# A change to a kernel

A Trainium2 kernel in raw Bass. Each change is traced through the code before it is run; then its result is given, and at the end why.

## The inputs

From the reference program:

~~~python
D_MODEL = 1024
BATCH = 1
SEQ = 128
DEPTH = 2
DEC_BATCH = 1
DEC_SEQ = 256
PAST_LEN = 128
GRID_W = 64
EPS = 1e-6
NEG_BIG = -1e30
ATTN_QBLK = 128
A_HEADS = 4
A_DIM = 32
ROPE_BASE = 10000.0
B_HEADS = 4
B_DK = 64
B_DV = 64
B_CHUNK = 32
C_HEADS = 4
C_DIM = 64
NA_WIN_H = 8
NA_WIN_W = 16
NA_QW = 16
NA_KW = NA_QW + NA_WIN_W
D_GROUPS = 4
D_GROUP_DIM = 64
A_W = A_HEADS * 2 * A_DIM
B_KW = B_HEADS * B_DK
B_VW = B_HEADS * B_DV
C_W = C_HEADS * C_DIM
D_W = D_GROUPS * D_GROUP_DIM
MIX_W = A_W + B_VW + C_W + D_W
PROJ_SPLITS = (A_W, A_W, A_W, B_KW, B_KW, B_KW, B_VW, B_VW, C_W, C_W, C_W, D_W)
PROJ_W = 3 * A_W + 3 * B_KW + 2 * B_VW + 3 * C_W + D_W
N_EXPERTS = 16
N_GROUPS = 4
TOP_K = 2
D_EXPERT = 512
kernel_name = "hybrid_dit_prefix_step"
_drawn_inputs = setup_inputs
def setup_inputs(seed: int = 0) -> dict:
    key = jax.random.key(seed)
    ks = jax.random.split(key, 26)
    f32 = jnp.float32
    nrm = lambda k, shape, s: jax.random.normal(k, shape, f32) * s
    return {
        "x_prompt": nrm(ks[0], (BATCH, SEQ, D_MODEL), 1.0),
        "x_sample": nrm(ks[1], (DEC_BATCH, DEC_SEQ, D_MODEL), 1.0),
        "cache_diff_k": nrm(ks[2], (DEC_BATCH, DEPTH, A_HEADS, PAST_LEN, 2 * A_DIM), 1.0),
        "cache_diff_v": nrm(ks[3], (DEC_BATCH, DEPTH, A_HEADS, PAST_LEN, 2 * A_DIM), 1.0),
        "cache_na_k": nrm(ks[4], (DEC_BATCH, DEPTH, C_HEADS, PAST_LEN, C_DIM), 1.0),
        "cache_na_v": nrm(ks[5], (DEC_BATCH, DEPTH, C_HEADS, PAST_LEN, C_DIM), 1.0),
        "state_hgrn": nrm(ks[6], (DEC_BATCH, DEPTH, 2, B_HEADS, B_DK, B_DV), 0.5),
        "c": nrm(ks[7], (DEC_BATCH, D_MODEL), 1.0),
        "c_ctx": nrm(ks[8], (D_MODEL,), 1.0),
        "norm1_g": 1.0 + nrm(ks[9], (DEPTH, D_MODEL), 0.05),
        "norm2_g": 1.0 + nrm(ks[10], (DEPTH, D_MODEL), 0.05),
        "ada_w": nrm(ks[11], (DEPTH, D_MODEL, 6 * D_MODEL), 0.5 * D_MODEL ** -0.5),
        "ada_b": nrm(ks[12], (DEPTH, 6 * D_MODEL), 0.02),
        "w_in": nrm(ks[13], (DEPTH, D_MODEL, PROJ_W), D_MODEL ** -0.5),
        "w_out": nrm(ks[14], (DEPTH, MIX_W, D_MODEL), MIX_W ** -0.5),
        "diff_lambda": nrm(ks[15], (DEPTH, 4, A_DIM), 0.1),
        "diff_subln_g": 1.0 + nrm(ks[16], (DEPTH, 2 * A_DIM), 0.05),
        "hgrn_lb_logits": nrm(ks[17], (DEPTH, 2, B_KW), 0.5),
        "hgrn_norm_g": 1.0 + nrm(ks[18], (DEPTH, B_DV), 0.05),
        "na_rpb": nrm(ks[19], (DEPTH, C_HEADS, 2 * NA_WIN_H - 1, 2 * NA_WIN_W - 1), 0.5),
        "router_w": nrm(ks[20], (D_MODEL, N_EXPERTS), D_MODEL ** -0.5),
        "router_b": nrm(ks[21], (N_EXPERTS,), 0.01),
        "moe_w_gate": nrm(ks[22], (DEPTH, N_EXPERTS, D_MODEL, D_EXPERT), D_MODEL ** -0.5),
        "moe_w_up": nrm(ks[23], (DEPTH, N_EXPERTS, D_MODEL, D_EXPERT), D_MODEL ** -0.5),
        "moe_w_down": nrm(ks[24], (DEPTH, N_EXPERTS, D_EXPERT, D_MODEL), D_EXPERT ** -0.5),
        "final_norm_g": 1.0 + nrm(ks[25], (D_MODEL,), 0.05),
    }
def setup_inputs(seed=0):
    import zlib
    import numpy as np
    out = dict(_drawn_inputs(seed))
    spreads = {}
    factors = {'state_hgrn': 8.0, 'hgrn_norm_g': 4.049}
    for name, (base, spread) in spreads.items():
        noise = np.random.default_rng([zlib.crc32(name.encode()), seed]).standard_normal(out[name].shape)
        drawn = base * np.exp(spread * noise) if base else spread * noise
        out[name] = __import__('jax').numpy.asarray(drawn.astype(out[name].dtype))
    for name, factor in factors.items():
        out[name] = (out[name] * factor).astype(out[name].dtype)
    return out
~~~

## The kernel

This version passes the check below. Parts that the changes do not touch are left out, as marked.

~~~python
import math
from contextlib import ExitStack
import numpy as np
import concourse.bass as bass
from concourse import mybir
F32 = mybir.dt.float32
U32 = mybir.dt.uint32
ALU = mybir.AluOpType
ACT = mybir.ActivationFunctionType
AX = mybir.AxisListType.X
P = 128
D = 1024
KC = D // P
L = 2
NT = 3
T = NT * P
# ... lines 17 to 20 left out
NE = 16
FE = 512
FC = FE // P
BANKS = 8
# ... lines 25 to 37 left out
EXP_PER_BODY = 4
CAP = 96
SMALL = 64
FIXED = 2
CAPS = [CAP, CAP, SMALL, CAP] + [SMALL, CAP, SMALL, CAP] * 2 + [SMALL] * 4
RANKS = NE - FIXED
NLARGE = CAPS[FIXED:].count(CAP)
RANK_OF = [CAPS[FIXED:at].count(CAPS[at]) + (0 if CAPS[at] == CAP else NLARGE) for at in range(FIXED, NE)]
MAXOV = 9
QT = 32
NOWHERE = 1 << 20
EMPTY = 1024
EJOBS = ["xt0", "xt1", "zt", "a", "dn0", "dn1", "u"]
NBODY = NE // EXP_PER_BODY
LATE = 2
assert sorted(RANK_OF) == list(range(RANKS)) and RANK_OF[-LATE:] == list(range(RANKS - LATE, RANKS))
LARGE_ONLY = ("u", "dn1")
def uses_before(kind, e):
    if kind == "small":
        return sum(c == SMALL for c in CAPS[:e])
    return sum(c == CAP for c in CAPS[:e]) if kind in LARGE_ONLY else e
def use_of(kind, i, es):
    if isinstance(i, int):
        return uses_before(kind, i * EXP_PER_BODY + es)
    per_body = uses_before(kind, 2 * EXP_PER_BODY) - uses_before(kind, EXP_PER_BODY)
    return i * per_body + (uses_before(kind, EXP_PER_BODY + es) - per_body)
def cap_of(i, es):
    return CAPS[i * EXP_PER_BODY + es] if isinstance(i, int) else CAPS[EXP_PER_BODY + es]
# ... lines 66 to 109 left out
    kind = what[0]
    if kind in ("cq", "ck", "cvdu"):
# ... lines 112 to 151 left out
        for job in layer_jobs(l):
# ... lines 153 to 160 left out
        for b, kind in enumerate(EJOBS):
# ... lines 162 to 166 left out
        for n_cm, kind in enumerate(("xt0", "xt1", "a", "u", "zt", "dn0")):
# ... lines 168 to 171 left out
def hybrid_step(nc, x_prompt, x_sample, cache_diff_k, cache_diff_v, cache_na_k, cache_na_v, state_hgrn, ada_w, ada_b,
# ... lines 173 to 176 left out
    with ExitStack() as ctx:
        def sb(name, shape, dt=F32):
            return ctx.enter_context(nc.sbuf_tensor(name, shape, dt))
        def sem(name):
            return ctx.enter_context(nc.semaphore(name))
# ... lines 182 to 184 left out
        gate = sb("gate", [P, 2, D])
        big = sb("big", [P, 7168])
        dbuf = sb("dbuf", [P, 2 * DCOLS])
        bbuf = sb("bbuf", [P, 3852])
# ... lines 189 to 200 left out
        lst = sb("lst", [P, NE, 4], U32)
        lsto = sb("lsto", [P, 4], U32)
# ... lines 203 to 208 left out
        ps = ctx.enter_context(nc.psum_tensor("ps", [P, BANKS, 512], F32))
        def carve(buf, at, *shape):
            names = "abcde"[:len(shape)]
            v = buf[:, at:at + int(np.prod(shape))]
            if len(shape) == 1:
                return v
            return v.rearrange(f"p ({' '.join(names)}) -> p {' '.join(names)}", **dict(zip(names, shape)))
# ... lines 216 to 225 left out
        cqT = carve(big, NT * PTOK, HP, T)
        ckT = carve(big, NT * PTOK + HP * T, HP, 4 * P)
        xn = carve(big, 0, NT, D)
        htok = carve(big, 0, NT, D)
        xov = carve(big, 0, D)
        ybuf = carve(big, NT * D, 2, D)
        sS = carve(big, NT * D + 2 * D, FE)
        zb = carve(big, NT * D + 2 * D + FE, FE)
        sU = carve(big, NT * D + 2 * D + 2 * FE, FE)
# ... lines 235 to 237 left out
            return v.rearrange("p (q c) -> p q c", c=FC)
        def hidden_half(t, b):
            return htok[:, t, :].rearrange("p (k q a) -> p q k a", k=KC, q=KC)[:, 4 * b:4 * b + 4]
        def by_row(v):
            return v.rearrange("p (q a k) -> p q k a", q=4, k=KC)
# ... lines 243 to 248 stand in the diff
        C2 = carve(bbuf, 3 * HP * T, HP, NT, 258)
        inplace = carve(bbuf, 20 * P, 2 * NT, CAP)
        record = carve(bbuf, 20 * P + 2 * NT * CAP, 2 * NT, 3, NE)
        moved_lists = carve(bbuf, 0, RANKS, 3, RANKS)
        lists = carve(bbuf, 3 * RANKS * RANKS, 3 * NE)
        picked = carve(bbuf, 3 * RANKS * RANKS + 3 * NE, RANKS, 3)
# ... lines 255 to 277 left out
        rows = rtmp[:, :]
# ... lines 279 to 329 left out
        def rtr(*shape):
            v = carve(attT[:, :, :].rearrange("p a b -> p (a b)"), rtr_at[0], *shape)
            rtr_at[0] += int(np.prod(shape))
            return v
# ... lines 334 to 337 left out
        logit, score, selv = rtr(NT, NE), rtr(NT, NE), rtr(NT, NE)
        eqv, oh1, oh2, rest, slotc = (rtr(NT * 4, 4) for _ in range(5))
        both, tmp3 = strided(oh1, 0, [NT * NE, 2], [NE, NT], [1, NE]), rtr(2, NT, NE)
        slotf = rtr(NT, 2)
        place6, kept = rtr(2 * NT), rtr(2 * NT)
        tokf = rtr(NT)
        posn, selm = rtr(NT, NE), rtr(NT, NE)
        cnt, novv, pin, pexc, ex2 = (rtr(NE) for _ in range(5))
        above_at = rtr_at[0]
        above = rtr(RANKS, RANKS)
        perm_at = rtr_at[0]
        perm = rtr(RANKS, RANKS)
        mat, mat2 = (carve(attT[:, :, :].rearrange("p a b -> p (a b)"), at, MAXOV, NE) for at in (above_at, perm_at))
        key, erank, over, order, is_late = rtr(RANKS), rtr(NE), rtr(NE), rtr(RANKS), rtr(NE)
        oeid, orow = rtr(MAXOV), rtr(MAXOV)
        m1, m2, gsc, gsel = (rtr(NT * 4) for _ in range(4))
# ... lines 354 to 359 stand in the diff
        d_x, d_const, d_par, d_row, d_out = (sem(n) for n in ("x_landed", "consts_landed", "params_landed", "rows_landed", "outputs_stored"))
        d_st, d_y = sem("scan_states_stored"), sem("y_stored")
        d_tabs, d_nk = sem("masks_and_records_landed"), sem("new_keys_stored")
# ... lines 363 to 378 stand in the diff
        skew = nc.dram_tensor("skew_rows", (L * H * RPB_H, GRID_W, RPER), F32, kind="Internal").ap()
        d_cache, d_state, d_bias, d_fin = (sem(n) for n in ("cache_landed", "state_landed", "bias_landed", "final_gain_landed"))
        ch_dve, ch_act, ch_pool = (sem(n) for n in ("vector_step", "scalar_step", "pool_step"))
        s_expc, s_sc, s_lbl, s_lbe = (sem(n) for n in ("exp_c_ready", "silu_c_ready", "init_exponents_ready", "init_exps_ready"))
        s_ss, s_xn = (sem(n) for n in ("sumsq_ready", "xnorm_ready"))
        s_mod, s_e, s_f, s_lf = (sem(n) for n in ("modulation_ready", "exp_z_ready", "forget_ready", "log_forget_ready"))
        s_diff, s_dec, s_X = (sem(n) for n in ("exponents_ready", "decays_ready", "operands_ready"))
        s_rope, s_bias, s_mx, s_pr, s_w = (sem(n) for n in ("rope_done", "bias_masked", "neg_max_ready", "c_latent_probs_ready", "weights_ready"))
        s_pss, s_psd, s_post = (sem(n) for n in ("sub_meansq_ready", "sub_deviations_ready", "subnorm_ready"))
        s_rows, s_half, s_up = sem("modulation_blocks_read"), sem("up_halves_copied"), sem("up_halves_added")
        s_yh = sem("result_halves_copied")
        s_diag, s_sq, s_rstd = sem("gate_diagonals_ready"), sem("head_squares_ready"), sem("head_rstd_ready")
        s_x, s_rl, s_re, s_y = (sem(n) for n in ("residual_done", "logits_ready", "router_exp_ready", "result_ready"))
        def bank(job, i=0):
            b, nth = place[job]
            return b, nth + i
        def begin(pe, job, i=0):
# ... lines 396 to 401 left out
        def ready(eng, job, i=0):
            b, nth = bank(job, i)
            eng.wait_ge(full[b], nth)
            return ps[:, b, :]
        def moved(eng, job, i=0):
            b, nth = bank(job, i)
            eng.wait_ge(free[b], nth)
        def release(eng, ins, job, i=0):
            b, nth = bank(job, i)
            ins.then_inc(free[b], 1)
            eng.wait_ge(free[b], nth)
# ... lines 413 to 418 left out
        def block_read(sp, blk):
            if blk[0] == "ada":
                sp.wait_ge(s_rows, MOD_ORDER.index(blk[1:]) + 1)
# ... lines 422 to 443 left out
        def product_of(l, i, es):
            kind = "u" if cap_of(i, es) == CAP else "a"
            return (kind, l), use_of(kind, i, es)
        def queue_place(kind, e):
            return next(q for q in range(3 * NE) if queued(q) == (kind, e))
        def exponents(eng, step, l, u):
            t, hp = UNITS[u]
            c2, out = C2[:, hp, t, :], dec[u % 2]
            for n, m in enumerate(LEVELS):
# ... lines 453 to 455 left out
                step(eng.tensor_tensor(strided(out, n * 2 * P + P + m, [-P, 2], [M, nb], [1, m]), right, ref, ALU.subtract))
                step(eng.tensor_tensor(strided(out, n * 2 * P, [P, 2], [M, nb], [1, m]), ref, left, ALU.subtract))
            at = NLEV * 2 * P
            step(eng.tensor_copy(out[:, at:at + P], c2[:, 1:129]))
            step(eng.tensor_copy(out[:, at + 3 * P:at + 4 * P], c2[:, 129:257]))
            step(eng.tensor_scalar(out[:, at + P:at + 2 * P], c2[:, 129:257], -1.0, c2[:, 257:258], ALU.mult, ALU.add))
# ... lines 462 to 469 stand in the diff
        def stored(eng, l, i, c):
            n = 16 * ((NE - LATE) // 2 * l + c // 2)
            if isinstance(i, int):
                if n + 16 * (EXP_PER_BODY // 2) * i > 0:
                    eng.wait_ge(d_sc[c % 2], n + 16 * (EXP_PER_BODY // 2) * i)
            else:
                eng.wait_ge(d_sc[c % 2], i * (16 * (EXP_PER_BODY // 2)) + n)
        block = ctx.enter_context(nc.Block())
        @block.sync
        def _(sp):
            sp.dma_start(par[:, :], params).then_inc(d_par, 16)
            def overflow_weights(l):
                o_ = ov[l]
                sp.wait_ge(s_nov, l + 1)
                n_ov = sp.value_load(ovt[0:1, 0:1], min_val=0, max_val=MAXOV)
                with sp.If(n_ov > 0):
                    for q in range(3, ESLOTS):
                        blk = ("expert", l, q)
                        sp.wait_ge(landed[SLOT_OF[blk]], 16 * NTH[blk])
                    sp.wait_ge(o_["table_ready"], 1)
                    with sp.Fori(0, n_ov) as r:
# ... lines 491 to 495 left out
                        sp.wait_ge(o_["tensor"], 4 * r + 4)
                        sp.sem_inc(sync_passed, 1)
# ... lines 498 to 500 left out
            def expert_block(l, j, landed_):
                kind_, e_ = queued(j)
                view, kc = {"a": (moe_w_gate, KC), "u": (moe_w_up, KC), "dn1": (moe_w_down, FC)}[kind_]
                if e_ >= FIXED:
                    if (l, e_) not in held:
                        if e_ == FIXED:
                            sp.wait_ge(s_order, l + 1)
# ... lines 508 to 511 left out
            for l in range(L):
                for i_n, blk in enumerate(ISSUE[l]):
# ... lines 514 to 522 left out
                    elif kind == "expert":
                        if j == HELD[l]:
                            sp.wait_ge(d_g[0], 16 * (NE // 2 * l + 1))
                        if j < ESLOTS and n >= SLOTS - 1:
                            if n == SLOTS + 1:
                                ready(sp, ("wo", l, 1, NT - 1))
                            else:
                                ready(sp, ("ao", l, len(ATT) - 1))
                                ready(sp, ("bo", l, NT - 1))
# ... lines 532 to 534 left out
                    else:
                        src = (w_in if kind == "win" else w_out)[l, :, j * 512:(j + 1) * 512]
                        sp.dma_start(slot_of(n).rearrange("p (k n) -> p k n", k=KC),
                                     src.rearrange("(k p) n -> p k n", p=P)).then_inc(landed[n], 16)
                moved(sp, ("lst", l))
                sp.wait_ge(s_late, l + 1)
                for s in range(2):
                    for b in range(2):
                        moved(sp, ("gbc", l, 1, s, b))
                for b in range(2):
# ... lines 545 to 551 stand in the diff
            sp.wait_ge(d_y, 16 * NT)
            sp.wait_ge(d_out, 16 * 3 * L)
            sp.wait_ge(d_nk, 16 * L)
        @block.gpsimd
        def _(pool):
            n_pool = [0]
            def step(ins):
                n_pool[0] += 1
                ins.then_inc(ch_pool, 1)
                pool.wait_ge(ch_pool, n_pool[0])
# ... lines 562 to 572 left out
            for l in range(L):
# ... lines 574 to 603 left out
                if l == 0:
                    for rows_, src in ((yrow[0:2 * P], x_prompt[0]), (yrow[2 * P:2 * T], x_sample[0])):
                        pool.dma_start(rows_.rearrange("(p k) d -> p k d", k=2),
                                       src.unsqueeze(1).broadcast_to([src.shape[0], 2, D])).then_inc(d_init, 16)
# ... lines 608 to 661 left out
                def gather(e):
                    cap = CAPS[e]
# ... lines 664 to 671 left out
                with pool.If(n_ov > 0):
                    pool.dma_start(table.rearrange("(p r) w -> p (r w)", p=P), slots0[:, 0:4 * NE * NT]).then_inc(o_["table_cleared"], 16)
                    pool.wait_ge(o_["table_cleared"], 16)
                    pool.wait_ge(o_["slots_ready"], 1)
                    for t in range(NT):
                        for k in range(2):
                            pool.indirect_dma_start(table, bass.IndirectOffsetOnAxis(slotu[:, t, k:k + 1], 0), pay[:, t, k, :],
                                                    None).then_inc(o_["slots_scattered"], 16)
                    pool.wait_ge(o_["slots_scattered"], 16 * 2 * NT)
                    pool.wait_ge(o_["table_ready"], 1)
                    with pool.Fori(0, n_ov) as r:
                        row = pool.value_load(ovt[0:1, bass.ds(r + (1 + MAXOV), 1)], min_val=0, max_val=(NE - 1) * T + 3 * CAP)
                        pool.dma_start(lsto[0:CAP, :], table[bass.ds(row, CAP)]).then_inc(o_["list_landed"], 16)
                        pool.wait_ge(o_["list_landed"], 16 * r + 16)
                        pool.sem_inc(pool_passed, 1)
                        pool.indirect_dma_start(xov[0:CAP, :], None, hrow, bass.IndirectOffsetOnAxis(lsto[0:CAP, 0:1], 0)).then_inc(o_["gathered"], 16)
                        pool.wait_ge(o_["vector"], 4 * r + 4)
                        pool.sem_inc(pool_passed, 1)
                        pool.indirect_dma_start(yrow, bass.IndirectOffsetOnAxis(lsto[0:CAP, 1:2], 0), ybuf[0:CAP, 0, :], None,
                                                bounds_check=2 * T - 1, oob_is_err=False).then_inc(o_["stored"], 16)
                        pool.wait_ge(o_["stored"], 16 * r + 16)
                        pool.sem_inc(pool_passed, 1)
                for e in range(NE + 1):
                    if e + 2 < NE:
                        ready(pool, ("xt1", l), e)
                        if e + 2 == FIXED:
                            pool.wait_ge(s_perm, l + 1)
                        gather(e + 2)
                    if l == 0 and e == 1:
# ... lines 701 to 716 stand in the diff
        @block.scalar
        def _(act):
            n_act = [0]
            def step(ins):
                n_act[0] += 1
                ins.then_inc(ch_act, 1)
                act.wait_ge(ch_act, n_act[0])
            def apart(ins):
                n_act[0] += 1
                ins.then_inc(ch_act, 1)
            def settled():
                act.wait_ge(ch_act, n_act[0])
            def squares_of(n, t):
                if n:
                    act.wait_ge(s_x, NT * (n - 1) + t + 1)
                elif t == 0:
# ... lines 733 to 735 left out
                act.activation(rs[:, t:t + 1], ss[:, t:t + 1], ACT.Sqrt, scale=1.0 / D, bias=eps).then_inc(s_ss, 1)
# ... lines 737 to 747 left out
            def rows_out(q, rows=rows):
                if q:
                    ready(act, ("mod", q - 1))
                act.wait_ge(s_rows, 4 * (q + 1))
                act.activation(rows, ps[:, MOD_BANK, :], ACT.Copy).then_inc(free[MOD_BANK], 1)
# ... lines 753 to 787 left out
            act.activation(e1, par_c, ACT.Exp, scale=-1.0).then_inc(s_expc, 1)
            for l in range(L):
# ... lines 790 to 800 left out
                act.activation(E, Z, ACT.Exp, scale=-1.0).then_inc(s_e, 1)
# ... lines 802 to 839 left out
                def attend(i):
                    if i < len(ATT):
# ... lines 842 to 849 left out
                        else:
                            scale = 32 ** -0.5 if m == "A" else 64 ** -0.5
# ... lines 852 to 915 left out
                act.activation(score, logit, ACT.Exp, scale=-1.0).then_inc(s_re, 1)
# ... lines 917 to 922 left out
                def expert(i, es, first=False, last=False, next_=True):
                    e = i * EXP_PER_BODY + es
                    if not last:
                        p = ready(act, ("a", l), e)
                        if not first:
                            moved(act, *product_of(l, i, es - 1))
                        if cap_of(i, es) == CAP:
                            act.activation(by_chunk(sS)[0:CAP], in_rows(p)[0:CAP], ACT.Silu)
                            release(act, act.activation(by_chunk(sU)[2 * QT:CAP], in_rows(p)[CAP:P], ACT.Copy), ("a", l), e)
                        else:
                            act.activation(by_chunk(sS)[0:SMALL], in_rows(p)[SMALL:P], ACT.Silu).then_inc(s_silu, 1)
                    if not first and (last or next_):
                        p, cap = ready(act, ("zt", l), e - 1), cap_of(i, es - 1)
                        release(act, act.activation(last_products if last else products_turned(cap), turned_rows(p, cap), ACT.Copy), ("zt", l), e - 1)
                    if next_:
                        turned_out(e + 1, (es + 1) % 2, cap_of(i, es + 1))
# ... lines 939 to 961 stand in the diff
                with act.If(n_ov > 0):
                    with act.Fori(0, n_ov) as r:
                        act.wait_ge(o_["tensor"], 4 * r + 2)
                        act.activation(sS[0:CAP], ps[0:CAP, 2, :], ACT.Silu).then_inc(o_["scalar"], 1)
                        act.wait_ge(o_["stored"], 16 * r + 16)
                if AHEAD[l]:
                    rows_out(group(*AHEAD[l][-1]), rows2)
                turned_out(0, 0, CAPS[0])
                for e in range(EXP_PER_BODY):
                    expert(0, e, first=(e == 0))
                with act.Fori(1, NBODY - 1) as i:
                    for e in range(EXP_PER_BODY):
                        expert(i, e)
                for e in range(EXP_PER_BODY):
                    expert(NBODY - 1, e, next_=(e < EXP_PER_BODY - 1))
                expert(NBODY, 0, last=True, next_=False)
            sum_squares(2 * L)
        @block.vector
        def _(dve):
            n_dve = [0]
            def step(ins):
                n_dve[0] += 1
                ins.then_inc(ch_dve, 1)
                dve.wait_ge(ch_dve, n_dve[0])
            def apart(ins):
                n_dve[0] += 1
                ins.then_inc(ch_dve, 1)
            def settled():
                dve.wait_ge(ch_dve, n_dve[0])
# ... lines 991 to 1123 left out
            for l in range(L):
# ... lines 1125 to 1172 left out
                def attend(i):
                    if i < len(ATT):
# ... lines 1175 to 1187 left out
                        else:
                            nm = 2 if m == "A" else 1
                            scale = 32 ** -0.5 if m == "A" else 64 ** -0.5
# ... lines 1191 to 1194 left out
                            dve.tensor_scalar(nmx[:, i % 2, 0:nm], mx[:, i % 2, 0:nm], -scale, None, ALU.mult).then_inc(s_mx, 1)
# ... lines 1196 to 1330 left out
                dve.tensor_scalar(lst[0:CAP, 0:FIXED, 0], p[0:CAP, 0:FIXED], float(EMPTY), None, ALU.add).then_inc(s_lst, 1)
                release(dve, dve.tensor_copy(lists[0:CAP], p[0:CAP, 0:3 * NE]), ("lst", l))
# ... lines 1333 to 1339 left out
                step(dve.tensor_scalar(lst[0:CAP, 0:FIXED, 1], lists[0:CAP, NE:NE + FIXED], float(EMPTY), None, ALU.add))
                dve.tensor_copy(lst[0:CAP, 0:FIXED, 2].bitcast(F32), lists[0:CAP, 2 * NE:2 * NE + FIXED]).then_inc(s_lst, 1)
                def in_order():
# ... lines 1343 to 1348 left out
                                           strided(perm[0:CAP], 0, [RANKS, RANKS], [0, 3], [1, RANKS]), ALU.mult))
                    step(dve.tensor_reduce(picked[0:CAP], moved_lists[0:CAP], AX, ALU.add))
                    step(dve.tensor_scalar(lst[0:CAP, FIXED:NE, 0:2], picked[0:CAP, :, 0:2], float(EMPTY), None, ALU.add))
                    dve.tensor_copy(lst[0:CAP, FIXED:NE, 2].bitcast(F32), picked[0:CAP, :, 2]).then_inc(s_perm, 1)
                    dve.wait_ge(s_perm, l + 1)
# ... lines 1354 to 1359 stand in the diff
                        turned_out(e + 1, (es + 1) % 2, cap_of(i, es + 1))
                    else:
                        p, cap = ready(dve, ("zt", l), e - 1), cap_of(i, es - 1)
                        release(dve, dve.tensor_copy(products_turned(cap), turned_rows(p, cap)), ("zt", l), e - 1)
                    if cap_of(i, es) == SMALL:
                        p = ready(dve, ("a", l), e)
                        dve.wait_ge(s_silu, use_of("small", i, es) + uses_before("small", NE) * l + 1)
                        ready(dve, ("zt", l), e - 1)
                        out, silu = (v.rearrange("p (c q) -> p c q", c=FC)[0:SMALL] for v in (zb, sS))
                        release(dve, dve.scalar_tensor_tensor(out=out, in0=silu, scalar=gate_of(e)[0:SMALL], in1=p.rearrange("p (q c) -> p c q", c=FC)[0:SMALL],
                                                              op0=ALU.mult, op1=ALU.mult), ("a", l), e)
                    else:
                        n_u = use_of("u", i, es)
                        p = ready(dve, ("u", l), n_u)
                        dve.wait_ge(s_half, n_u + uses_before("u", NE) * l + 1)
                        dve.tensor_tensor(sU.rearrange("p (c q) -> p c q", c=FC)[0:2 * QT], sU.rearrange("p (c q) -> p c q", c=FC)[0:2 * QT],
                                          p.rearrange("p (q c) -> p c q", c=FC)[0:2 * QT], ALU.add).then_inc(s_up, 1)
                        dve.wait_ge(s_up, n_u + uses_before("u", NE) * l + 1)
# ... lines 1378 to 1391 stand in the diff
                with dve.If(n_ov > 0):
                    n_own = [0]
                    def own(ins):
                        n_own[0] += 1
                        ins.then_inc(o_["vector_step"], 1)
                        dve.wait_ge(o_["vector_step"], n_own[0])
# ... lines 1398 to 1402 left out
                    dve.tensor_copy(slotu[:, :, :], slotf).then_inc(o_["slots_ready"], 1)
                    own(dve.tensor_tensor(pexc, pin, novv, ALU.subtract))
# ... lines 1405 to 1420 left out
                    dve.tensor_copy(ovt[0:1, 1 + MAXOV:1 + 2 * MAXOV], orow[0:1, :]).then_inc(o_["table_ready"], 1)
                    dve.wait_ge(o_["slots_ready"], 1)
                    dve.wait_ge(o_["table_ready"], 1)
                    with dve.Fori(0, n_ov) as r:
                        def sub(ins, n):
                            ins.then_inc(o_["vector"], 1)
                            dve.wait_ge(o_["vector"], 4 * r + n)
                        dve.wait_ge(o_["tensor"], 4 * r + 1)
                        sub(dve.tensor_copy(hTg[:, 0, :, :].rearrange("p (a b) c -> p a (b c)", a=2), ps[:, 0:2, 0:4 * CAP]), 1)
                        dve.wait_ge(o_["tensor"], 4 * r + 2)
                        dve.wait_ge(o_["scalar"], r + 1)
                        sub(dve.scalar_tensor_tensor(out=by_chunk(zb)[0:CAP], in0=in_rows(sS)[0:CAP], scalar=lsto[0:CAP, 2:3].bitcast(F32),
                                                     in1=in_rows(ps[:, 3, :])[0:CAP],
# ... lines 1434 to 1445 stand in the diff
                step(dve.tensor_tensor(tmp3, both, is_late.unsqueeze(1).unsqueeze(1).broadcast_to([P, 2, NT, NE]), ALU.mult))
                step(dve.tensor_reduce(kept, tmp3.rearrange("p k t e -> p (k t) e"), AX, ALU.add))
                step(dve.scalar_tensor_tensor(out=kept, in0=place6, scalar=float(CAPS[-1]), in1=kept, op0=ALU.is_lt, op1=ALU.mult))
                dve.tensor_scalar(kept, kept, -1.0, 1.0, ALU.mult, ALU.add).then_inc(s_late, 1)
                for j in range(LATE):
                    for t in range(NT):
                        apart(dve.tensor_scalar(tokf[SMALL * j:SMALL * (j + 1), t:t + 1], lst[0:SMALL, NE - LATE + j, 0:1],
                                                -float(P * t), None, ALU.add))
                settled()
                step(dve.tensor_tensor(late, places.unsqueeze(1).broadcast_to([P, NT, P]), tokf.unsqueeze(2).broadcast_to([P, NT, P]),
                                       ALU.is_equal))
                for e in range(EXP_PER_BODY):
                    expert(0, e, first=(e == 0))
# ... lines 1459 to 1493 stand in the diff
                        release(dve, dve.tensor_tensor(xs, xs, p, ALU.add), job)
                    dve.engine_nop().then_inc(s_x, 1)
# ... lines 1496 to 1511 stand in the diff
                    normalize(2 * l + 2, t)
        @block.tensor
        def _(pe):
            def slot(l, kind, j):
                blk = (kind, l, j)
                pe.wait_ge(landed[SLOT_OF[blk]], 16 * NTH[blk])
                return ring[:, SLOT_OF[blk], :].rearrange("p (k n) -> p k n", k=KC)
            def fill(ins, job, i=0):
                ins.then_inc(full[bank(job, i)[0]], 1)
# ... lines 1521 to 1524 left out
            def keep_running(n, b=MOD_BANK):
                for _ in range(n):
                    pe.matmul(ps[:, b, :], ident, dftl[:, 0, :], start=True, stop=True)
# ... lines 1528 to 1570 left out
            for l in range(L):
# ... lines 1572 to 1843 left out
                def turn_rows(i, es):
                    pe.wait_ge(d_g[es % 2], i * (16 * EXP_PER_BODY // 2) + 16 * (NE // 2 * l + es // 2 + 1))
# ... lines 1846 to 1849 left out
                def expert(i, es, first=False, last=False, next_=True):
# ... lines 1851 to 1903 left out
                    if not first and before_large:
                        n_dn = use_of("dn1", i, es - 1)
# ... lines 1906 to 1914 left out
                with pe.If(n_ov > 0):
# ... lines 1916 to 1919 left out
                    with pe.Fori(0, n_ov) as r:
# ... lines 1921 to 1929 left out
                        matmuls(ps[0:CAP, 3, :], [(hTg[:, 0, k, :], wu[:, k, :]) for k in range(KC)]).then_inc(o_["tensor"], 1)
# ... lines 1931 to 1935 left out
                        for b in range(2):
                            ins = matmuls(ps[0:CAP, 5 + b, :], [(zTg[:, f, :], wd[:, f, b * 512:(b + 1) * 512]) for f in range(FC)])
                        ins.then_inc(o_["tensor"], 1)
                        pe.wait_ge(o_["vector"], 4 * r + 4)
                    pe.wait_ge(o_["blocks_again"], 48)
# ... lines 1941 to 1944 left out
                    mod_turn(group(*AHEAD[l][-1]), rows2)
                for e in range(EXP_PER_BODY):
                    expert(0, e, first=(e == 0))
                with pe.Fori(1, NBODY - 1) as i:
                    for e in range(EXP_PER_BODY):
                        expert(i, e)
# ... lines 1951 to 1965 stand in the diff
    def dft(n):
        ang = 2 * np.pi * (np.outer(np.arange(n), np.arange(n)) % n) / n
        return np.cos(ang), np.sin(ang)
    parts = [np.eye(P)]
    c, s = dft(P)
    parts.append(np.concatenate([c, s], 1) / math.sqrt(P))
    c, s = dft(2 * P)
    parts.append((np.concatenate([c, s], 1) / math.sqrt(2 * P)).reshape(2, P, 512).transpose(1, 0, 2))
    c, s = dft(64)
    parts += [np.kron(np.eye(2), c) / 8.0, -np.kron(np.eye(2), s) / 8.0]
# ... lines 1976 to 1979 left out
    parts.append(np.repeat(cos, 2, -1).reshape(2, P, 32).transpose(1, 0, 2))
    parts.append(sin.reshape(2, P, 16).transpose(1, 0, 2))
# ... lines 1982 to 1987 left out
    parts.append(np.tile(np.array([4.0, 3.0, 2.0, 1.0]), (P, 1)))
    parts.append(np.triu(np.ones((P, P)), 1))
    parts += [np.tile(v.astype(np.float64), (P, 1)) for v in (np.arange(NE), np.arange(NE) * T, np.arange(MAXOV))]
    parts.append((np.arange(P)[:, None] % 32 == np.arange(NE)[None]).astype(np.float64))
    parts.append(np.full((P, 1), EPS))
    parts.append(np.tile(np.arange(P, dtype=np.float64), (P, 1)))
    token = np.arange(T).reshape(NT, P)
    parts.append(np.stack([np.stack([token - EMPTY, 2 * token + k - EMPTY], -1) for k in range(2)]).transpose(2, 0, 1, 3))
    parts.append(np.tile(np.array(RANK_OF, np.float64), (P, 1)))
# ... lines 1997 to 2041 left out
~~~

## The check

Each version is built for the chip and then run in the instruction-level simulator with its race detector on. The run must end, and the outputs must be finite and agree with the reference within bounds. A version can fail by a data race, a semaphore race, a deadlock, NaN or inf, wrong values, a read of memory that it has not written, or a refusal by the build. The simulator fills memory that was never written with NaN and refuses most reads of bytes that still belong to an earlier tile.

## Change 1, to the kernel above

~~~diff
--- before.py
+++ after.py
@@ -243,6 +243,7 @@
         yr = [carve(buf, 0, NT, D) for buf in (big, bbuf)]
         late = carve(bbuf, NT * D, NT, P)
         fin = ring[:, SLOTS - 1, 0:D]
+        gate_rows = [carve(bbuf, 2 * D, D), carve(big, 2 * NT * D, D)]
         junk = carve(big, 2 * NT * D, D)
         qT = carve(bbuf, 0, HP, T)
         kT = carve(bbuf, HP * T, 2, HP, T)
@@ -354,6 +355,7 @@
         gm = rtr(NT)
         den = rtr(NT)
         gates = rtr(NT, NE)
+        sample_row, sample_half = rtr(NE), rtr(NE)
         full = [sem(f"bank{b}_filled") for b in range(BANKS)]
         free = [sem(f"bank{b}_read_out") for b in range(BANKS)]
         landed = [sem(f"slot{s}_landed") for s in range(ESLOTS)]
@@ -363,16 +365,16 @@
         d_skew = sem("skew_rows_written")
         d_hrow = sem("hidden_rows_stored")
         s_inpl, s_lst = sem("slot_columns_ready"), sem("slot_lists_ready")
-        d_yr = [sem(f"expert_rows_landed{t}") for t in range(NT)]
+        d_yr = [[sem(f"expert_rows_landed{t}_{k}") for k in range(2)] for t in range(NT)]
         d_g = [sem(f"gathered{i}") for i in range(2)]
         d_sc = [sem(f"expert_rows_stored{i}") for i in range(2)]
         s_sel, s_nov = (sem(n) for n in ("choices_ready", "overflow_count_ready"))
         s_order, s_perm, s_silu = (sem(n) for n in ("expert_order_ready", "ordered_lists_ready", "small_silu_ready"))
-        s_late, s_kept, d_init = sem("late_rows_known"), sem("rows_of_kept_picks"), sem("expert_rows_first_written")
-        s_fold, s_sum, s_px = sem("late_rows_gated"), sem("picks_summed"), sem("picks_added_to_residual")
+        s_late, d_init = sem("late_rows_known"), sem("expert_rows_first_written")
+        s_fold, s_rows_out, s_roots = sem("late_rows_gated"), sem("expert_rows_gated"), sem("inverse_roots_ready")
         sync_passed, pool_passed = sem("sync_passed"), sem("pool_passed")
         ov = [{k: sem(f"ov{l}_{k}") for k in ("weights_landed", "tensor", "vector", "scalar", "list_landed", "gathered", "stored",
-                                        "table_cleared", "slots_scattered", "blocks_again", "slots_ready", "table_ready", "vector_step")} for l in range(L)]
+                                        "table_cleared", "slots_scattered", "blocks_again", "slots_ready", "table_ready", "vector_step", "gate_step")} for l in range(L)]
         table = nc.dram_tensor("slot_table", (NE * T, 4), U32, kind="Internal").ap()
         hrow = nc.dram_tensor("hidden_rows", (T, D), F32, kind="Internal").ap()
         yrow = nc.dram_tensor("expert_rows", (2 * T, D), F32, kind="Internal").ap()
@@ -462,8 +464,6 @@
             step(eng.tensor_scalar(out[:, at + 2 * P:at + 3 * P], c2[:, 1:129], -1.0, c2[:, 128:129], ALU.mult, ALU.add))
             eng.tensor_copy(out[:, at + 4 * P:at + 4 * P + 2], strided(c2, 128, [129, 2])).then_inc(s_diff, 1)
             eng.wait_ge(s_diff, l * len(UNITS) + u + 1)
-        def late_rows(s):
-            return ybuf[:, s, :]
         def gate_of(e):
             at = slice(e, e + 1) if isinstance(e, int) else bass.ds(e, 1)
             return lst[:, at, 2].bitcast(F32)
@@ -545,7 +545,7 @@
                     sp.wait_ge(d_sc[b], 16 * ((NE - LATE) // 2) * (l + 1))
                 for t in range(NT):
                     for k in range(2):
-                        sp.dma_start(yr[k][:, t, :], yrow.rearrange("(t p k) d -> t k p d", t=NT, k=2)[t, k]).then_inc(d_yr[t], 16)
+                        sp.dma_start(yr[k][:, t, :], yrow.rearrange("(t p k) d -> t k p d", t=NT, k=2)[t, k]).then_inc(d_yr[t][k], 16)
             for t in range(NT):
                 sp.wait_ge(s_y, t + 1)
                 sp.dma_start(y_sample[0, (t - 1) * P:t * P] if t else y_prompt[0], xn[:, t, :]).then_inc(d_y, 16)
@@ -701,16 +701,12 @@
                         pool.wait_ge(d_init, 32)
                     if 0 < e <= NE - LATE:
                         cap = CAPS[e - 1]
-                        moved(pool, ("dn0", l), e - 1)
                         if cap == CAP:
-                            moved(pool, ("dn1", l), uses_before("dn1", e - 1))
+                            pool.wait_ge(s_rows_out, uses_before("dn1", NE) * l + uses_before("dn1", e))
+                        else:
+                            moved(pool, ("dn0", l), e - 1)
                         pool.indirect_dma_start(yrow, bass.IndirectOffsetOnAxis(lst[0:cap, e - 1, 1:2], 0), ybuf[0:cap, (e - 1) % 2, :], None,
                                                 bounds_check=2 * T - 1, oob_is_err=False).then_inc(d_sc[(e - 1) % 2], 16)
-                for t in range(NT - 1):
-                    y = yr[0][:, t, :]
-                    pool.wait_ge(s_sum, NT * l + t + 1)
-                    step(pool.tensor_tensor(y, y, gate[:, min(t, 1), :], ALU.mult))
-                    pool.tensor_tensor(x[:, t, :], x[:, t, :], y, ALU.add).then_inc(s_px, 1)
                 if l == L - 1:
                     pool.dma_start(fin, final_norm_g.partition_broadcast(P)).then_inc(d_fin, 16)
             pool.wait_ge(d_st, 16 * HP * 2 * L)
@@ -939,23 +935,13 @@
                     if not last and cap_of(i, es) == CAP:
                         p = ready(act, ("u", l), use_of("u", i, es))
                         act.activation(by_chunk(sU)[0:2 * QT], in_rows(p)[2 * QT:P], ACT.Copy).then_inc(s_half, 1)
-                    if not first and next_:
+                    if not first and next_ and cap_of(i, es - 1) == CAP:
                         p = ready(act, ("dn0", l), e - 1)
                         stored(act, l, i, es - 1)
-                        if cap_of(i, es - 1) == CAP:
-                            act.activation(ybuf[0:CAP, (es - 1) % 2, 0:512], p[0:CAP], ACT.Copy)
-                            release(act, act.activation(ybuf[2 * QT:CAP, (es - 1) % 2, 512:1024], p[CAP:P], ACT.Copy), ("dn0", l), e - 1)
-                        else:
-                            act.activation(ybuf[0:SMALL, (es - 1) % 2, 0:512], p[0:SMALL], ACT.Copy)
-                            release(act, act.activation(ybuf[0:SMALL, (es - 1) % 2, 512:1024], p[SMALL:P], ACT.Copy), ("dn0", l), e - 1)
+                        act.activation(ybuf[0:CAP, (es - 1) % 2, 0:512], p[0:CAP], ACT.Copy)
+                        release(act, act.activation(ybuf[2 * QT:CAP, (es - 1) % 2, 512:1024], p[CAP:P], ACT.Copy), ("dn0", l), e - 1)
                     if last:
                         act.activation(rneg[:, 0, :], eps, ACT.Sqrt)
-                        act.wait_ge(s_late, l + 1)
-                        for t in range(NT):
-                            first_picks(t)
-                def first_picks(t):
-                    act.wait_ge(d_yr[t], 32 * (l + 1))
-                    act.activation(yr[0][:, t, :], yr[0][:, t, :], ACT.Copy, scale=kept[:, t:t + 1]).then_inc(s_kept, 1)
                 o_ = ov[l]
                 act.wait_ge(s_nov, l + 1)
                 n_ov = act.value_load(ovt[0:1, 0:1], min_val=0, max_val=MAXOV)
@@ -1354,6 +1340,26 @@
                 def turned_out(e, at, cap):
                     p = ready(dve, ("xt0", l), e)
                     release(dve, dve.tensor_copy(rows_turned(at, cap)[:, 0:4, :], turned_rows(p, cap)), ("xt0", l), e)
+                def rows_out(i, es):
+                    e, cap, y = i * EXP_PER_BODY + es, cap_of(i, es), ybuf[:, es % 2, :]
+                    g = gate_rows[0]
+                    gate_rows_of(e, cap, g)
+                    if cap == CAP:
+                        n_dn = use_of("dn1", i, es)
+                        p = ready(dve, ("dn1", l), n_dn)
+                        stored(dve, l, i, es)
+                        half = y[0:2 * QT, 512:1024]
+                        dve.tensor_copy(half, p[2 * QT:P]).then_inc(s_yh, 1)
+                        dve.wait_ge(s_yh, n_dn + uses_before("dn1", NE) * l + 1)
+                        release(dve, dve.tensor_tensor(half, half, p[0:2 * QT], ALU.add), ("dn1", l), n_dn)
+                        moved(dve, ("dn0", l), e)
+                        dve.tensor_tensor(y[0:CAP], y[0:CAP], g[0:CAP], ALU.mult).then_inc(s_rows_out, 1)
+                        dve.wait_ge(s_rows_out, n_dn + uses_before("dn1", NE) * l + 1)
+                    else:
+                        p = ready(dve, ("dn0", l), e)
+                        stored(dve, l, i, es)
+                        dve.tensor_tensor(y[0:SMALL, 0:512], p[0:SMALL], g[0:SMALL, 0:512], ALU.mult)
+                        release(dve, dve.tensor_tensor(y[0:SMALL, 512:D], p[SMALL:P], g[SMALL:P, 512:D], ALU.mult), ("dn0", l), e)
                 def expert(i, es, first=False, next_=True):
                     e = i * EXP_PER_BODY + es
                     if next_:
@@ -1378,14 +1384,22 @@
                         moved(dve, ("a", l), e)
                         release(dve, dve.scalar_tensor_tensor(out=zb[0:CAP], in0=sS[0:CAP], scalar=gate_of(e)[0:CAP], in1=sU[0:CAP],
                                                               op0=ALU.mult, op1=ALU.mult), ("u", l), n_u)
-                    if not first and cap_of(i, es - 1) == CAP:
-                        n_dn = use_of("dn1", i, es - 1)
-                        p = ready(dve, ("dn1", l), n_dn)
-                        stored(dve, l, i, es - 1)
-                        half = ybuf[0:2 * QT, (es - 1) % 2, 512:1024]
-                        dve.tensor_copy(half, p[2 * QT:P]).then_inc(s_yh, 1)
-                        dve.wait_ge(s_yh, n_dn + uses_before("dn1", NE) * l + 1)
-                        release(dve, dve.tensor_tensor(half, half, p[0:2 * QT], ALU.add), ("dn1", l), n_dn)
+                    if not first and next_:
+                        rows_out(i, es - 1)
+                def gate_rows_of(e, cap, buf, rows_of_sample=None):
+                    for r, c in ((slice(0, CAP), slice(0, D)),) if cap == CAP else \
+                            ((slice(0, SMALL), slice(0, 512)), (slice(SMALL, P), slice(512, D))):
+                        if rows_of_sample is None:
+                            scalar = (sample_row if cap == CAP else sample_half)[r, slice(e, e + 1) if isinstance(e, int) else bass.ds(e, 1)]
+                        else:
+                            scalar = rows_of_sample[r]
+                        apart(dve.scalar_tensor_tensor(out=buf[r, c], in0=gate[r, 1, c], scalar=scalar, in1=gate[r, 0, c],
+                                                       op0=ALU.mult, op1=ALU.add))
+                    settled()
+                for s in range(2):
+                    for b in range(2):
+                        moved(dve, ("gbc", l, 1, s, b))
+                step(dve.tensor_tensor(gate[:, 1, :], gate[:, 1, :], gate[:, 0, :], ALU.subtract))
                 o_ = ov[l]
                 dve.wait_ge(s_nov, l + 1)
                 n_ov = dve.value_load(ovt[0:1, 0:1], min_val=0, max_val=MAXOV)
@@ -1434,12 +1448,22 @@
                                                      op0=ALU.mult, op1=ALU.mult), 2)
                         dve.wait_ge(o_["tensor"], 4 * r + 3)
                         sub(dve.tensor_copy(zTg.rearrange("p a b -> p (a b)"), ps[:, 4, 0:FC * CAP]), 3)
+                        own_row = dve.tensor_scalar(sample_row[0:CAP, 0:1], lsto[0:CAP, 0:1], float(P), None, ALU.is_ge)
+                        own_row.then_inc(o_["gate_step"], 1)
+                        dve.wait_ge(o_["gate_step"], 2 * r + 1)
+                        dve.scalar_tensor_tensor(out=gate_rows[0][0:CAP], in0=gate[0:CAP, 1, :], scalar=sample_row[0:CAP, 0:1],
+                                                 in1=gate[0:CAP, 0, :], op0=ALU.mult, op1=ALU.add).then_inc(o_["gate_step"], 1)
+                        dve.wait_ge(o_["gate_step"], 2 * r + 2)
                         dve.wait_ge(o_["tensor"], 4 * r + 4)
-                        sub(dve.tensor_copy(ybuf[0:CAP, 0, :], ps[0:CAP, 5:7, :].rearrange("p a b -> p (a b)")), 4)
+                        sub(dve.tensor_tensor(ybuf[0:CAP, 0, :], ps[0:CAP, 5:7, :].rearrange("p a b -> p (a b)"), gate_rows[0][0:CAP], ALU.mult), 4)
                         dve.wait_ge(o_["stored"], 16 * r + 16)
                 dve.wait_ge(s_lst, 2 * l + 2)
                 turned_out(0, 0, CAPS[0])
                 in_order()
+                apart(dve.tensor_scalar(sample_row[0:CAP], lst[0:CAP, :, 0], float(P), None, ALU.is_ge))
+                for r in (slice(0, SMALL), slice(SMALL, P)):
+                    apart(dve.tensor_scalar(sample_half[r], lst[0:SMALL, :, 0], float(P), None, ALU.is_ge))
+                settled()
                 if AHEAD[l]:
                     modulation(group(*AHEAD[l][-1]))
                 step(dve.tensor_scalar(is_late, erank, float(RANKS - LATE), None, ALU.is_ge))
@@ -1459,35 +1483,28 @@
                 with dve.Fori(1, NBODY - 1) as i:
                     for e in range(EXP_PER_BODY):
                         expert(i, e)
-                def summed(t):
-                    dve.wait_ge(s_kept, NT * l + t + 1)
-                    y = yr[0][:, t, :]
-                    dve.scalar_tensor_tensor(out=y, in0=yr[1][:, t, :], scalar=kept[:, NT + t:NT + t + 1], in1=y, op0=ALU.mult,
-                                             op1=ALU.add).then_inc(s_sum, 1)
-                    dve.wait_ge(s_sum, NT * l + t + 1)
-                def gated_rows(j):
+                def added(t, k):
+                    dve.wait_ge(d_yr[t][k], 16 * (l + 1))
+                    step(dve.scalar_tensor_tensor(out=x[:, t, :], in0=yr[k][:, t, :], scalar=kept[:, NT * k + t:NT * k + t + 1], in1=x[:, t, :],
+                                                  op0=ALU.mult, op1=ALU.add))
+                def late_rows(j):
                     job, n = (("dn0", l), NE - 2) if j == 0 else (("dnz", l), 0)
+                    gate_rows_of(NE - 2 + j, SMALL, gate_rows[1])
                     p, r = ready(dve, job, n), slice(SMALL * j, SMALL * (j + 1))
-                    for s in range(2):
-                        for b in range(2):
-                            h = slice(SMALL * b, SMALL * (b + 1))
-                            c = slice(512 * b, 512 * (b + 1))
-                            if j == 0 and b == 0:
-                                dve.wait_ge(d_sc[s], 16 * ((NE - LATE) // 2) * (l + 1))
-                            ins = dve.tensor_tensor(late_rows(s)[r, c], p[h], gate[h, s, c], ALU.mult)
-                            if 2 * s + b == 3:
-                                release(dve, ins, job, n)
-                            elif j == 0:
-                                step(ins)
-                            else:
-                                ins.then_inc(s_fold, 1)
-                def added(t):
-                    y = yr[0][:, t, :]
-                    step(dve.tensor_tensor(y, y, gate[:, min(t, 1), :], ALU.mult))
-                    step(dve.tensor_tensor(x[:, t, :], x[:, t, :], y, ALU.add))
+                    if j == 0:
+                        dve.wait_ge(d_sc[0], 16 * ((NE - LATE) // 2) * (l + 1))
+                    for b in range(2):
+                        h, c = slice(SMALL * b, SMALL * (b + 1)), slice(512 * b, 512 * (b + 1))
+                        ins = dve.tensor_tensor(ybuf[r, 0, c], p[h], gate_rows[1][h, c], ALU.mult)
+                        if b == 1:
+                            release(dve, ins, job, n)
+                        elif j == 0:
+                            apart(ins)
+                        else:
+                            ins.then_inc(s_fold, 1)
+                    if j == 0:
+                        settled()
                 def completed(t):
-                    if t < NT - 1:
-                        dve.wait_ge(s_px, (NT - 1) * l + t + 1)
                     for b in range(2):
                         job, xs = ("cm", l, t, b), x[:, t, b * 512:(b + 1) * 512]
                         p = ready(dve, job)
@@ -1496,16 +1513,15 @@
                     dve.wait_ge(s_x, NT * (2 * l + 1) + t + 1)
                 for e in range(EXP_PER_BODY):
                     expert(NBODY - 1, e, next_=(e < EXP_PER_BODY - 1))
-                for s in range(2):
-                    for b in range(2):
-                        moved(dve, ("gbc", l, 1, s, b))
-                gated_rows(0)
-                summed(0)
-                gated_rows(1)
-                summed(1)
+                late_rows(0)
+                added(0, 0)
+                added(0, 1)
+                late_rows(1)
+                added(1, 0)
+                added(1, 1)
                 completed(0)
-                summed(2)
-                added(2)
+                added(2, 0)
+                added(2, 1)
                 completed(1)
                 completed(2)
                 for t in range(NT):
@@ -1951,15 +1967,14 @@
                 for e in range(EXP_PER_BODY):
                     expert(NBODY - 1, e, next_=(e < EXP_PER_BODY - 1))
                 expert(NBODY, 0, last=True, next_=False)
+                pe.wait_ge(s_fold, l + 1)
                 for t in range(NT):
                     for b in range(2):
-                        job, s = ("cm", l, t, b), min(t, 1)
+                        job = ("cm", l, t, b)
                         p = begin(pe, job)
-                        if t == 0 or (t, b) == (1, 0):
-                            pe.wait_ge(s_fold, 3 * l + 2 * s + b + 1)
-                        if (t, b) == (1, 1):
+                        if (t, b) == (0, 1):
                             moved(pe, ("dnz", l))
-                        fill(pe.matmul(p, late[:, t, :], late_rows(s)[:, b * 512:(b + 1) * 512], start=True, stop=True), job)
+                        fill(pe.matmul(p, late[:, t, :], ybuf[:, 0, b * 512:(b + 1) * 512], start=True, stop=True), job)
                 if l < L - 1:
                     keep_running(9)
 def constants():
~~~

### Trace

1. The hunks in order.
 - `gate_rows`: bbuf columns 2048 to 3071 and big columns 6144 to 7167.
 - `sample_row`, `sample_half`: 32 more columns in attT.
 - Semaphores: `d_yr` becomes 3x2; `s_kept`, `s_sum`, `s_px` go; `s_rows_out`, `s_roots`, `gate_step` come.
 - `late_rows(s)` helper goes; sync increments `d_yr[t][k]`.
 - Pool: stores of large experts wait on `s_rows_out`; the loop on `s_sum` that updated x is removed.
 - Scalar: small dn0 copies and `first_picks` go.
 - Vector: `rows_out`, `gate_rows_of`, a subtraction in gate, overflow gating, sample flags, `added(t, k)`, `late_rows(j)`.
 - Tensor: one `s_fold` wait, and late matmuls from `ybuf[:, 0]`.

2. Does `gate_rows[0]` hit live data? Bbuf 2048 to 3071 overlaps `inplace` (2560 to 3135), which feeds the list matmul; vector has read that result before its first write here. It misses `picked` (ends at 678) and `late` (starts at 3072). The yr[1] DMA for t=2 writes these columns, but sync first waits `d_sc[b], 16 * ((NE - LATE) // 2) * (l + 1)`, that is 7 stores on each parity. Store 13 follows the dn0 release that reads `g`. Ordered. `kT` and `C2` overlap it too; other users of bbuf are left out.

3. `gate_rows[1]` covers sU and junk. sU is last used by large expert 11. Scalar writes junk only after `s_x` for tile 0, and vector increments that in `completed(0)`, after `late_rows(1)`. Ordered.

4. Counts of `s_rows_out`. Large experts are 0, 1, 3, 5, 7, 9, 11, so 7 a layer. For expert 0 vector waits 0+7l+1 and pool, at e=1, waits 7l+1. For expert 3 both give 7l+3; for expert 11 both give 7l+7. Equal.

5. `stored(dve, l, i, es)`: expert 11 is (3, -1), n = 16(7l-1)+96, which is 80 for l=0: five odd stores (1, 3, 5, 7, 9). Loop body i=1 with es=-1 gives 16 for expert 3, store 1 done. Small slots are now guarded by vector and large ones by both engines.

6. Large row product: `moved(dve, ("dn0", l), e)` waits for scalar's second copy, and scalar is strict FIFO, so both copies are in. The right half was waited on by its `release`. Could vector wait in a cycle? Scalar's dn0 copy for e-1 needs tensor work and store e-3, and vector's transposes and product for e come before `rows_out`. The printed lines show no cycle; the tensor order is left out.

7. Operands. `gate_rows_of` has in0, in1 and scalar from partition 0, or all from 64. Row products take at most one PSUM and one SBUF tensor. `sample_half[64:128]` reads lst rows 0 to 63, a single input. All legal. The lst entries are complete after `in_order()`; a token of at least 128 selects the sample row, and gate[0] + flag x (gate[1] - gate[0]) matches the former `min(t, 1)`. Empty entries (1024) scatter out of bounds.

8. The subtraction in gate waits for all four `gbc` releases. Scalar's printed code from the overflow block on evacuates no `gbc`, so those copies come earlier and need nothing from the later vector code. Overflow gating is ordered by `gate_step` 2r+1 and 2r+2.

9. `added` reads `kept` without a direct vector wait on `s_late`. Sync waits `s_late` before issuing the yr DMAs, and vector waits on `d_yr`, so the read is ordered. Index NT*k+t matches the k-major layout.

10. Late rows: `s_fold` rises once a layer, after the j=1 left half; the right half follows from `moved(pe, ("dnz", l))` at (0, 1). The j=0 rows precede both through `settled()`. `ybuf[:, 0]` is free after `d_sc[0]` reaches its seven stores. Closed.

11. The removed pool loop took two waits with it: `pool.wait_ge(s_sum, NT * l + t + 1)` for t=0, 1. Directly after it stands `pool.dma_start(fin, ...)`, with `fin = ring[:, SLOTS - 1, 0:D]`. What orders that write against tensor reads of the ring slot? Formerly `summed(1)` came after `gated_rows(1)`, which needed dnz, the down product of expert 15. So every expert matmul had finished before `fin` was issued.

12. Now in layer 1, pool at e=13 waits xt1 of 13 and gathers 15. At e=14 it waits `moved(pool, ("dn0", l), 13)` and issues store 13. At e=15 and e=16 no wait fires, since e + 2 < 16 and e <= 14 are false. `fin` is then issued. Vector releases dn0 of 13 inside `expert(3, 2)`, that is expert 14, before it has handled expert 15. Tensor still has matmuls of experts 14 and 15 to run.

13. Does slot SLOTS-1 hold their weights? Expert blocks fill all ESLOTS: `if j < ESLOTS and n >= SLOTS - 1` shows experts landing in slot SLOTS-1, with n reaching at least SLOTS+1. There are 48 blocks a layer, three per expert, and the last ones, 44 to 47, belong to experts 14 and 15. A slot takes 4096 fp32 columns, 16 KiB per partition. With 208 KiB usable, as the Trainium skill's SBUF page gives, and big, bbuf, gate, x and dbuf beside the ring, few slots fit. With eight in rotation, the last residents are blocks 40 to 47, and SLOTS-1 <= 5 lies among the slots before the top two. SLOT_OF is left out, but a rotation puts a block of expert 14 or 15 there.

14. A semaphore wait on tensor progress past expert 15 is absent. The DMA page says ordering comes from waits before issue, and none past expert 15 remains here. If that slot last held weights of expert 15, the write could meet tensor's weight reads.

15. Forecast: the gating arithmetic and the new counts hold. The final-gain DMA lost the waits that kept it behind the last expert matmuls, so the race detector should report a ring-slot write unordered with tensor reads in layer 1. Wrong values would come second. The remaining doubt is the unseen slot map.

Verdict before the run: it fails with a data race (chance of passing: 10 in 100).

### Result

The version failed with a data race.

~~~text
RaceCondition: Single-core race (core 0)
READ(bbuf) without proper synchronization with prior op WRITE(bbuf) which is DVE instruction #626, but this READ is only synchronized with DVE instructions through #625.
Prior Instruction I-4863 : DVE TensorScalarPtr out=[dt.float32@bbuf_set+2048:[[3852, 64], [1, 512]]] in=[dt.float32@gate_set+1024:[[2048, 64], [1, 512]], dt.float32@attT_set:R[DVE_tmp_4868][[1536, 64], [1, 1]], dt.float32@gate_set:[[2048, 64], [1, 512]]] op0=AluOpType.mult reverse0=False op1=AluOpType.add reverse1=False apply_transpose=False is_tensor_scalar_addr=False is_scalar_tensor_tensor=True is_tensor_tensor_scan=False negate_second_output=False  update:S[vector_step]++1
Current Instruction I-4880 : DVE TensorTensor wait:S[expert_rows_stored0]>=R[DVE_tmp_4819] out=[dt.float32@big_set+3072:[[7168, 64], [1, 512]]] in=[dt.float32@ps_set+2048:[[4096, 64], [1, 512]], dt.float32@bbuf_set+2048:[[3852, 64], [1, 512]]] op=AluOpType.mult 
~~~

## Trying a fix

`gate_rows_of` writes `gate_rows[0]` at bbuf+2048 (DVE #626, I-4863), and the small branch of `rows_out` reads it (I-4880), synchronized only through #625. The helper uses `apart` and `settled`. Inside `dve.Fori(1, NBODY - 1)` their Python count `n_dve[0]` is fixed when the body is emitted, while `vector_step` rises on every pass. On pass i=2 the wait is already met; after the loop the count also stays too low. The register scalar `DVE_tmp_4868` places the write in that loop. A repair by a wait needs a count that follows expert and layer: experts 0 to 15 each call the helper once a layer, giving NE*l+e+1. The unused `s_roots` can carry it. Likely, `fin` also lost its order after expert 15; pool gets a wait on `completed(0)`.

~~~diff
--- before.py
+++ after.py
@@ -372,5 +372,5 @@
         s_order, s_perm, s_silu = (sem(n) for n in ("expert_order_ready", "ordered_lists_ready", "small_silu_ready"))
         s_late, d_init = sem("late_rows_known"), sem("expert_rows_first_written")
-        s_fold, s_rows_out, s_roots = sem("late_rows_gated"), sem("expert_rows_gated"), sem("inverse_roots_ready")
+        s_fold, s_rows_out, s_grows = sem("late_rows_gated"), sem("expert_rows_gated"), sem("gate_rows_ready")
         sync_passed, pool_passed = sem("sync_passed"), sem("pool_passed")
         ov = [{k: sem(f"ov{l}_{k}") for k in ("weights_landed", "tensor", "vector", "scalar", "list_landed", "gathered", "stored",
@@ -708,4 +708,5 @@
                         pool.indirect_dma_start(yrow, bass.IndirectOffsetOnAxis(lst[0:cap, e - 1, 1:2], 0), ybuf[0:cap, (e - 1) % 2, :], None,
                                                 bounds_check=2 * T - 1, oob_is_err=False).then_inc(d_sc[(e - 1) % 2], 16)
+                pool.wait_ge(s_x, NT * (2 * l + 1) + 1)
                 if l == L - 1:
                     pool.dma_start(fin, final_norm_g.partition_broadcast(P)).then_inc(d_fin, 16)
@@ -1394,7 +1395,8 @@
                         else:
                             scalar = rows_of_sample[r]
-                        apart(dve.scalar_tensor_tensor(out=buf[r, c], in0=gate[r, 1, c], scalar=scalar, in1=gate[r, 0, c],
-                                                       op0=ALU.mult, op1=ALU.add))
-                    settled()
+                        ins = dve.scalar_tensor_tensor(out=buf[r, c], in0=gate[r, 1, c], scalar=scalar, in1=gate[r, 0, c],
+                                                       op0=ALU.mult, op1=ALU.add)
+                    ins.then_inc(s_grows, 1)
+                    dve.wait_ge(s_grows, e + NE * l + 1)
                 for s in range(2):
                     for b in range(2):
~~~

Each call now raises its own semaphore once, on its last write, and waits for a value that grows with the loop register. Vector completes in order, so the small branch's first write is covered too. Experts 0 to 13, then 14 and 15, give 16 a layer. The `s_x` wait puts `fin` behind expert 15; vector's `completed(0)` needs nothing later from pool, so no cycle shows. Left-out users of bbuf or big may hide another race. Chance of passing: 77 in 100.

The patched version passed the check.

The pass confirms that counting each expert's gate rows in `s_grows` cures the reported race; the patched version was not run on a chip. The wait on `s_x` adds more order than that fault needs: it guesses at left-out lines about `fin`, no run tested it alone, and it holds Pool in layer 0 too. The gating change stays whole.

## Why change 1 failed

The rule comes from the code: a wait inside a runtime loop, on a semaphore that every trip raises further, needs a term in the loop index to cover that trip's increments, because the body is built once. Before the change the printed vector code of that body waited for counts that carry the loop index, not for `n_dve`. Each trip of the failing version adds 3(1), 4(2), 5(1), 6(2) = 6 increments, so later `step` waits are 6 behind after layer 0's loop and 12 behind after layer 1's.

On a chip (not run) the reported pair is likely ordered: the skill's held model and its intervening-op finding apply. Later adjacent reads, such as the two `added` calls on one tile, lose their waits; the skill measured a stale tail where the next op read only the tail of the tile just written, which does not settle these full-tile reads.

The trace in hindsight. The forecast of a data race came true by a wrong cause: steps 11 to 14 blamed the `fin` DMA, and the reported race is in bbuf. The failing run does not name `fin`, and the patched version adds a wait in front of it, so neither run settles whether `fin` was ordered. `SLOT_OF`, which tells whose weights the slot holds last, is left out.

Step 13 rested on a guess ("With eight in rotation"). The printed Pool code bears out step 14's missing wait past expert 15, but the race of step 15 needs the slot map that step 13 guessed.

Step 10, "The j=0 rows precede both through `settled()`", is false: in the failing version that wait is at least 6 increments behind by then; the wait in `release` on the second product covers those rows. Step 15, "the new counts hold", is false: the `n_dve` waits in `gate_rows_of` fail on trip 2. Step 7, "Row products take at most one PSUM and one SBUF tensor", is false for a large expert: `dve.tensor_tensor(y[0:CAP], y[0:CAP], g[0:CAP], ALU.mult)` reads two SBUF tensors. Both start at partition 0, so the product is still legal.

No step ran `settled()` over the loop's second trip. The counts in steps 2, 4 and 5 recompute correctly.

To carry over. When a helper that waits on a Python-side running count is newly called inside a runtime loop, evaluate its wait value on the second trip and after the loop. Where every trip raises the semaphore further, a wait in the body that is to cover that trip's increments needs a term in the loop index, and a wait after the loop that is to cover them all must count the increments of all trips.
